# A change to a kernel

A Trainium2 kernel in raw Bass. Each change is traced through the code before it is run; then its result is given, and at the end why.

## The inputs

From the reference program:

~~~python
D_MODEL = 1024
BATCH = 1
SEQ = 512
DEPTH = 1
GRID_W = 64
CTX_LEN = 256
F_GROUPS = 4
F_GROUP_DIM = 128
F_WIDTH = F_GROUPS * F_GROUP_DIM
DN_HEADS = 8
DN_HEAD_DIM = 128
DN_WIDTH = DN_HEADS * DN_HEAD_DIM
DN_CHUNK = 64
SHORT_CONV = 5
N_DIR = 2
N_BRANCH = 2
COL_A = 0
COL_B = COL_A + N_DIR * DN_HEADS
COL_K = COL_B + N_DIR * DN_HEADS
COL_V = COL_K + DN_WIDTH
COL_Q = COL_V + DN_WIDTH
COL_Z = COL_Q + DN_WIDTH
COL_F = COL_Z + DN_WIDTH
COL_G = COL_F + F_WIDTH
IN_COLS = COL_G + N_BRANCH * D_MODEL
PEER_HEADS = 8
PEER_N_KEYS = 128
PEER_EXPERTS = PEER_N_KEYS * PEER_N_KEYS
PEER_KEY_DIM = 256
PEER_TOPK = 16
PEER_TOKEN_BLOCK = 128
N_MOD = 6
DEEPNORM_ALPHA = (2 * DEPTH) ** 0.25
DEEPNORM_BETA = (8 * DEPTH) ** -0.25
LN_EPS = 1e-6
RMS_EPS = 1e-6
L2_EPS = 1e-6
kernel_name = "hybrid_fnet_deltanet_peer_dit_layer"
_drawn_inputs = setup_inputs
def setup_inputs(seed: int = 0) -> dict:
    key = jax.random.key(seed)
    ks = jax.random.split(key, 20)
    def nrm(k, shape, s):
        return jax.random.normal(k, shape, jnp.float32) * s
    dir_shape = (DEPTH, N_DIR, DN_HEADS)
    dt = jnp.exp(jax.random.uniform(ks[9], dir_shape, jnp.float32, math.log(1e-3), math.log(1e-1)))
    return {
        'x': nrm(ks[0], (BATCH, SEQ, D_MODEL), 1.0),
        'c': nrm(ks[1], (BATCH, D_MODEL), 1.0),
        'ctx': nrm(ks[2], (BATCH, CTX_LEN, D_MODEL), 1.0),
        'c_ctx': nrm(ks[3], (D_MODEL,), 1.0),
        'w_ada': nrm(ks[4], (DEPTH, D_MODEL, N_MOD * D_MODEL), 0.5 * D_MODEL ** -0.5),
        'b_ada': nrm(ks[5], (DEPTH, N_MOD * D_MODEL), 0.02),
        'w_in': nrm(ks[6], (DEPTH, D_MODEL, IN_COLS), D_MODEL ** -0.5),
        'conv_w': nrm(ks[7], (DEPTH, SHORT_CONV, 3 * DN_WIDTH), SHORT_CONV ** -0.5),
        'a_log': jnp.log(jax.random.uniform(ks[8], dir_shape, jnp.float32, 1.0, 16.0)),
        'dt_bias': dt + jnp.log(-jnp.expm1(-dt)),
        'dn_norm_w': 1.0 + nrm(ks[10], (DEPTH, DN_HEAD_DIM), 0.02),
        'w_four': nrm(ks[11], (DEPTH, F_WIDTH, D_MODEL), F_WIDTH ** -0.5),
        'w_dn': nrm(ks[12], (DEPTH, DN_WIDTH, D_MODEL), DN_WIDTH ** -0.5),
        'w_out': nrm(ks[13], (DEPTH, D_MODEL, D_MODEL), DEEPNORM_BETA * D_MODEL ** -0.5),
        'ln_g': 1.0 + nrm(ks[14], (DEPTH, 2, D_MODEL), 0.02),
        'ln_b': nrm(ks[15], (DEPTH, 2, D_MODEL), 0.02),
        'peer_w_query': nrm(ks[16], (DEPTH, D_MODEL, PEER_HEADS * PEER_KEY_DIM), D_MODEL ** -0.5),
        'peer_sub_keys': nrm(ks[17], (DEPTH, PEER_HEADS, 2, PEER_N_KEYS, PEER_KEY_DIM // 2),
                             (PEER_KEY_DIM // 2) ** -0.5),
        'peer_u': nrm(ks[18], (DEPTH, PEER_EXPERTS, D_MODEL), D_MODEL ** -0.5),
        'peer_v': nrm(ks[19], (DEPTH, PEER_EXPERTS, D_MODEL), DEEPNORM_BETA * PEER_HEADS ** -0.5),
    }
def setup_inputs(seed=0):
    import zlib
    import numpy as np
    out = dict(_drawn_inputs(seed))
    spreads = {}
    factors = {'ctx': 8.0,
     'c_ctx': 8.0,
     'b_ada': 6.666,
     'a_log': 5.816,
     'dt_bias': 3.064,
     'dn_norm_w': 8.0}
    for name, (base, spread) in spreads.items():
        noise = np.random.default_rng([zlib.crc32(name.encode()), seed]).standard_normal(out[name].shape)
        drawn = base * np.exp(spread * noise) if base else spread * noise
        out[name] = __import__('jax').numpy.asarray(drawn.astype(out[name].dtype))
    for name, factor in factors.items():
        out[name] = (out[name] * factor).astype(out[name].dtype)
    return out
~~~

## The kernel

This version passes the check below. Parts that the changes do not touch are left out, as marked.

~~~python
import math
from contextlib import ExitStack
import numpy as np
import concourse.bass as bass
from concourse import mybir
F32 = mybir.dt.float32
F32R = mybir.dt.float32r
U32 = mybir.dt.uint32
ACT = mybir.ActivationFunctionType
ALU = mybir.AluOpType
AX = mybir.AxisListType
P = 128
D = 1024
KB = D // P
SEQ, CTX, GRID_W = 512, 256, 64
LAT = SEQ // P
CT = CTX // P
NCH = CT + LAT
H = 8
# ... lines 20 to 23 left out
LEVELS = 7
HB = P // 2
FG = 4
# ... lines 27 to 29 left out
RMS_EPS = 1e-6
L2_EPS = 1e-6
FAR = -1.0e30
GTOK = 64
# ... lines 34 to 39 stand in the diff
G_STORE = (0, 2, 4, 5)
GL_PARTS, GQ_PARTS = 2, 3
FACTOR_PARTS = GL_PARTS + GQ_PARTS
T_HEAD = 0
T_F = T_HEAD + 4 * H
T_FOUR = T_F + FG
# ... lines 46 to 53 left out
DT = SEQ - P
# ... lines 55 to 71 left out
RING = 4
# ... lines 73 to 78 left out
C_U = C_ID + P
C_NEG = C_U + 2 * P
C_LVL = C_NEG + 2 * P
C_IDH = C_LVL + LEVELS * HB
# ... lines 83 to 89 stand in the diff
    c = np.zeros((P, C_ALL), np.float32)
    r = np.arange(P)
    c[:, C_ID:C_ID + P] = np.eye(P)
    j, i = r[:, None], r[None, :]
# ... lines 94 to 97 left out
    for lv in range(LEVELS):
# ... lines 99 to 101 left out
        near = -1.0 * (low | low.T) if lv < LEVELS - 1 else np.full((P, P), -1.0)
        c[0:HB, C_LVL + lv * HB:C_LVL + (lv + 1) * HB] = near[0:HB, 0:HB]
        c[HB:P, C_LVL + lv * HB:C_LVL + (lv + 1) * HB] = near[HB:P, HB:P]
    c[:, C_IDH:C_IDH + HB] = r[:, None] % HB == np.arange(HB)
    c[:, C_ONE:C_ONE + P] = 1.0
# ... lines 107 to 118 stand in the diff
    return ap.unsqueeze(len(shape)).to_broadcast([*shape, n])
def rep(ap, n):
    shape = [int(s) for s in ap.shape]
    return ap.unsqueeze(1).to_broadcast([shape[0], n, *shape[1:]])
class Map:
    def __init__(self, nc, at, end):
        self.nc, self.at, self.end = nc, at, end
    def branch(self):
        return Map(self.nc, self.at, self.end)
    def facing(self, other):
        self.at += (other.at - self.at) % LINE
        return self
    def __call__(self, name, shape, dt=F32):
        t = self.nc.alloc_sbuf_tensor_at(name, [P, *shape], dt, offset=self.at)
        self.at += (4 * int(np.prod(shape)) + 31) // 32 * 32
        assert self.at <= self.end, (name, self.at, self.end)
        return t
def layer_kernel(nc, A):
    stack = ExitStack()
    with stack:
        def sem(name):
            return stack.enter_context(nc.semaphore(name))
        def sems(name, n):
            return [sem(f"{name}{i}") for i in range(n)]
        bank = [stack.enter_context(nc.psum_tensor(f"bank{i}", [P, 512], F32)) for i in range(2)]
        pair = stack.enter_context(nc.psum_tensor("pair", [P, D], F32))
        bank += [pair[:, 0:512], pair[:, 512:1024]]
        bank += [stack.enter_context(nc.psum_tensor(f"bank{i}", [P, 512], F32)) for i in range(4, 8)]
        buf = Map(nc, (nc.sbuf_base + 31) // 32 * 32, nc.sbuf_usable_end)
        spent = buf.branch()
        spent.at += 4 * C_U
        cst = buf("cst", [C_ALL])
        raw = buf("raw", [2, KB * P])
        weights = buf.branch()
        w_hi = buf("w_hi", [RING, KB * P], F32R)
        row_first = buf.branch()("row_first", [ADA_FIRST * P])
        w_lo = buf("w_lo", [RING, KB * P], F32R)
        spare = buf.branch()
        hole_i = buf.branch()("hole_i", [KB, SEQ])
        lat_hi = buf("lat_hi", [KB, SEQ], F32R)
        hole_j = buf.branch()("hole_j", [KB, SEQ])
        ada_c = buf.branch()("ada_c", [4, KB * P])
        lat_lo = buf("lat_lo", [KB, SEQ], F32R)
# ... lines 162 to 171 left out
        ident = cst[:, C_ID:C_ID + P]
        ident_h = cst[:, C_IDH:C_IDH + HB]
        ones = cst[:, C_ONE:C_ONE + P]
        iota = cst[:, C_IOTA:C_IOTA + P]
        def u_dir(d):
            return cst[:, C_U + d * P:C_U + (d + 1) * P]
        def neg_dir(d):
            return cst[:, C_NEG + d * P:C_NEG + (d + 1) * P]
        after = buf.branch()
        dn = buf("dn", [H, SEQ])
        buf.facing(weights)
        fou = buf.branch()
# ... lines 184 to 195 left out
        inp = buf.branch()
# ... lines 197 to 209 left out
        cv = buf("cv", [2, SEQ])
        kT = buf("kT", [NCH * P])
        qT = buf("qT", [SEQ])
        vT = buf("vT", [NCH * P])
        kk_diag = buf("kk_diag", [NCH, P])
        sqq = buf("sqq", [SEQ])
        Kn = buf("Kn", [NCH, P])
        kS = buf("kS", [NCH * P])
        Vt = buf("Vt", [NCH, P])
# ... lines 219 to 228 stand in the diff
        St = buf("St", [NDIR, 2, P])
        row = buf("row", [ADA_W])
        fT = buf.branch()("fT", [FG, SEQ])
        dY = buf("dY", [NU, P])
        Lt = buf("Lt", [NCH, P])
        sqo_t = buf("sqo_t", [SEQ])
# ... lines 235 to 242 left out
        fy_hi = ctx_hi[:, :, :].rearrange("p a b -> p (a b)").rearrange("p (a b) -> p a b", a=FG)
        fy_lo = ctx_lo[:, :, :].rearrange("p a b -> p (a b)").rearrange("p (a b) -> p a b", a=FG)
        fou.at += 4 * 2 * KB * CTX
# ... lines 246 to 253 stand in the diff
        ma = low("ma", [3, SEQ])
        assert low.at <= mer.at - 4 * KB * SEQ
        dn_hi = mer("dn_hi", [H, SEQ], F32R)
        dn_lo = mer("dn_lo", [H, SEQ], F32R)
        mg_hi = mer("mg_hi", [KB, SEQ], F32R)
        mg_lo = mer("mg_lo", [KB, SEQ], F32R)
        raw_more = after.branch()("raw_more", [2, KB * P])
        after.at += 4 * 2 * KB * P
        x1_late = after("x1_late", [2, D])
        pst = after.branch()
# ... lines 264 to 268 left out
        pst_end = pst.at
# ... lines 270 to 275 left out
        assert spent.at <= nc.sbuf_base + 4 * C_ONE
        eidT = after("eidT", [3, DT])
        gu = after("gu", [4, DT])
        keys = after.branch()
        found = keys.branch()
        sk = keys("sk", [2 * PH, P])
        qq = keys("qq", [RING, SEQ])
# ... lines 283 to 288 left out
        keys.at = max(keys.at, found.at)
# ... lines 290 to 298 left out
        gs = after.branch()("gs", [2, P, GTOK])
# ... lines 300 to 303 left out
        top = buf.branch()
        top.at = (nc.sbuf_usable_end - 4 * (ROWS + 1) * D) // 32 * 32
        assert max(keys.at, after.at + 4 * 2 * P * GTOK) <= top.at
# ... lines 307 to 314 left out
        assert after.at <= top.at
# ... lines 316 to 331 left out
        mods_done = sem("mods_done")
# ... lines 333 to 370 left out
        xt_done = sem("xt_done")
# ... lines 372 to 384 left out
        sq_sum = sem("sq_sum")
# ... lines 386 to 390 left out
        out_done = sem("out_done")
        gc_st = sem("gc_st")
        dy_ld = sem("dy_ld")
        qts_ld = sem("qts_ld")
        ld_late, ld_gb = sem("ld_late"), sem("ld_gb")
        x1_out = sem("x1_out")
# ... lines 397 to 403 stand in the diff
        mer_mm = sem("mer_mm")
        sig = sem("sig")
        mer_v = sem("mer_v")
# ... lines 407 to 478 left out
        def flat3(t):
            return t.rearrange("p a b -> p (a b)")
        K_LAT, K_CTX, V_LAT, V_CTX, Q_LAT, Z_LAT = range(6)
        P_BANK = (2, 0, 7, 0, 1, 7)
        P_SLOT = (0, 0, 1, 1, 2, 3)
# ... lines 484 to 489 stand in the diff
            nc.tensor.matmul(out, hi, rl, start=False, stop=False)
            return nc.tensor.matmul(out, lo, rh, start=False, stop=stop)
        def w_block(slot, k):
            c = slice(k * P, (k + 1) * P)
            return w_hi[:, slot, c], w_lo[:, slot, c]
        block = stack.enter_context(nc.Block())
        @block.sync
        def _(sp_):
            def load_w(n, slot):
                sp_.dma_start(raw_at(slot), A["w"][n]).then_inc(raw_full[slot], 16)
            def load_ada(m, slot):
                sp_.dma_start(ada[:, slot, :], A["w_ada"][m]).then_inc(ada_full[slot], 16)
            sp_.dma_start(cond[:, :, :], A["cond"]).then_inc(ld_cond, 16)
            sp_.dma_start(b_ada[:, :], A["b_ada"]).then_inc(ld_cond, 16)
            for t in range(NCH):
                src = A["ctx"][t * P:(t + 1) * P, :] if t < CT else A["x"][(t - CT) * P:(t - CT + 1) * P, :]
                sp_.dma_start(xin[:, t, :], src).then_inc(ld_x[t], 16)
                sp_.dma_start(first_ada(t), A["w_ada"][t]).then_inc(ada_in[t // 4], 16)
                if t == 3:
                    sp_.dma_start(cst[:, :], A["cst"]).then_inc(ld_cst, 16)
            sp_.dma_start(ab_w[:, :, :], A["ab_w"]).then_inc(ld_ab, 16)
            sp_.dma_start(dtb[:, :], A["dtb"].partition_broadcast(P)).then_inc(ld_ab, 16)
            sp_.dma_start(alog[:, :], A["alog"].partition_broadcast(P)).then_inc(ld_ab, 16)
            for m in range(NCH, 12):
                sp_.dma_start(first_ada(m), A["w_ada"][m]).then_inc(ada_in[m // 4], 16)
            for m in range(12, ADA_FIRST):
                sp_.dma_start(first_ada(m), A["w_ada"][m]).then_inc(gu_st[m - 12], 16)
            sp_.dma_start(cw[:, :, :], A["cw"]).then_inc(ld_head, 16)
            sp_.dma_start(nrm_w[:, :], A["nrm_w"]).then_inc(ld_head, 16)
# ... lines 519 to 529 left out
            def load_decay_rows(h):
                sp_.dma_start(flat3(dY[:, :, :]), gc_dram[h].partition_broadcast(P)).then_inc(dy_ld, 16)
# ... lines 532 to 565 left out
            mid = (T_OUT - T_F) // 2 - 2
# ... lines 567 to 569 left out
            sp_.wait_ge(part_lo, FG + H)
# ... lines 571 to 645 left out
            for b in range(LAT):
# ... lines 647 to 650 left out
                sp_.dma_start(A["out"][b * P:(b + 1) * P, :], xo[:, b, :]).then_inc(st_out, 16)
            sp_.wait_ge(st_out, LAT * 16)
        @block.scalar
        def _(act):
            def hi(n, i, m, slot):
                act.wait_ge(raw_full[slot % 2], (i * m[0] + m[1]) * 16)
                nc.scalar.copy(w_hi[:, slot, :], raw[:, slot % 2, :]).then_inc(hi_done, 1)
# ... lines 658 to 660 left out
            def first_row(c):
                act.wait_ge(ada_mm, 4 * c + 4)
                nc.scalar.copy(row_first[:, c * ADA_W:(c + 1) * ADA_W], bank[3 + c][:, :]).then_inc(row_done, 1)
# ... lines 664 to 666 left out
            nc.scalar.copy(ab_hi[:, :, :], ab_w[:, :, :]).then_inc(ab_split, 1)
            nc.scalar.activation(expa[:, :], alog[:, :], ACT.Exp).then_inc(gate_act, 1)
            first_row(2)
            for k in range(KB):
                act.wait_ge(mods_done, 1 if k < KB // 2 else 2)
# ... lines 672 to 677 left out
                nc.scalar.copy(lat_hi[:, k, :], hm[:, k % 2, CTX:]).then_inc(hin_hi, 1)
                act.wait_ge(hin_lo, ctx_mod(k))
                nc.scalar.copy(ctx_hi[:, k, :], hm[:, k % 2, 0:CTX]).then_inc(hin_hi, 1)
# ... lines 681 to 688 left out
            nc.scalar.copy(abT[0:32, CTX:], bank[4][0:32, :]).then_inc(ab_split, 1)
            nc.scalar.copy(abT[0:32, 0:CTX], bank[5][0:32, 0:CTX]).then_inc(ab_split, 1)
# ... lines 691 to 701 left out
            def silu_of(n, o):
                dst, a, b = ((kT, CTX, CTX + SEQ), (kT, 0, CTX), (vT, CTX, CTX + SEQ), (vT, 0, CTX), (qT, 0, SEQ))[o]
                act.wait_ge(conv, n * 5 + (o + 1))
                nc.scalar.activation(dst[:, a:b], cv[:, o % 2, 0:b - a], ACT.Silu).then_inc(silu, 1)
            def next_hi(n, j):
                hi(None, n, (2, 3 + j // 2), j)
            def square_q(n):
                act.wait_ge(sq_sum, n)
                act.wait_ge(silu, n * 5 + 5)
                nc.scalar.activation(sqq[:, :], qT[:, :], ACT.Square, scale=math.sqrt(RMS_EPS * P)).then_inc(sq_done, 1)
# ... lines 712 to 715 left out
            def identity_x(n):
                act.wait_ge(mx_mm, n * 14)
                nc.scalar.copy(Xh[:, :, :, :].rearrange("p d c n -> p (d c) n"), rep(ident_h, NU)).then_inc(id_done, 1)
            def identity_xt(n):
                act.wait_ge(xtt_mm, n * 12)
                act.wait_ge(xt_done, n * 18)
                nc.scalar.copy(XTh[:, :, :, :].rearrange("p d c n -> p (d c) n"), rep(ident_h, NU)).then_inc(id_done, 1)
# ... lines 723 to 725 left out
            def diagonal_xt(h):
                act.wait_ge(solve, h * 12)
                act.wait_ge(xt_done, h * 18 + 12)
                for z in range(2):
                    nc.scalar.copy(XT[half(z), :, :, half(z)].rearrange("p d c n -> p (d c) n"),
                                   XTh[half(z), :, :, :].rearrange("p d c n -> p (d c) n")).then_inc(xt_done, 1)
            def silu_z(n):
                act.wait_ge(proj, n * 6 + 6)
                nc.scalar.activation(flat3(dn[:, bass.ds(n, 1), :]), bank[P_BANK[Z_LAT]][:, :], ACT.Silu).then_inc(z_done, 1)
            def keys_lat(n):
                act.wait_ge(turned, n * 4 + 2)
                act.wait_ge(kd_done, n * 3)
                nc.scalar.copy(flat3(Kn[:, CT:NCH, :]), bank[0][:, :]).then_inc(kev, 1)
            def keys_ctx(n):
                act.wait_ge(turned, n * 4 + 4)
                nc.scalar.copy(flat3(Kn[:, 0:CT, :]), bank[6][:, 0:CTX]).then_inc(kev, 1)
# ... lines 742 to 749 left out
            def square_o(h):
                act.wait_ge(o_done, h + 1)
                act.wait_ge(ssqo, h)
                nc.scalar.activation(sqo_t[:, :], bank[2][:, :], ACT.Square, scale=1.0 / math.sqrt(P)).then_inc(sqo, 1)
            def ada_row(h):
                act.wait_ge(ada_mm, h * 4 + (ADA_FIRST + 4))
                nc.scalar.copy(row[:, :], bank[5][:, :]).then_inc(row_done, 1)
            def inverse(h, fin):
                for lv in range(1, LEVELS - 1):
                    for g in range(2):
                        act.wait_ge(xt_done, h * 18 + (2 * (lv - 1) + g + 1))
                        nc.scalar.copy(as_pairs(flat3(W[:, 3 * g:3 * g + 3, :]), lv),
# ... lines 762 to 809 left out
            nc.scalar.copy(gT[0:H * NU, :], bank[6][0:H * NU, 0:P]).then_inc(gate_act, 1)
# ... lines 811 to 834 left out
                next_head(h)
            inverse(H - 1, True)
            def hi_n(q, i=0, per=0):
# ... lines 838 to 843 stand in the diff
                if m == 1:
                    ada_row(H - 1)
                act.wait_ge(f_mm, m + 1)
                nc.scalar.copy(fT[:, m, :], bank[F_BANK[m % 2]][:, :]).then_inc(f_ev, 1)
# ... lines 848 to 859 stand in the diff
                act.wait_ge(f_mm, FG + m + 1)
                nc.scalar.copy(fourT[:, m, :], bank[m % 2][:, :]).then_inc(f_ev, 1)
                if m % 2:
                    hi_n(T_FOUR + RING + m // 2)
            act.wait_ge(part_lo, FG + H)
            x_rows = A["x"].rearrange("(b p) n -> p b n", p=P)
            act.dma_start(x1_late[:, :, :], x_rows[:, 2:4, :]).then_inc(ld_late, 16)
            for i in range(2):
                act.wait_ge(g2_mm, i + 1)
                nc.scalar.copy(g1row[:, i * 512:(i + 1) * 512], bank[6 + i][:, :]).then_inc(g2_ev, 1)
            with act.Fori(0, 2) as i:
                for m in range(4):
                    for t in range(2):
# ... lines 873 to 875 left out
                        hi_n(T_MERGE + RING + 3 * m + t, i, 12)
                    act.wait_ge(mer_v, i * 12 + (3 * m + 3))
                    nc.scalar.copy(mg_hi[:, bass.ds(i * 4 + m, 1), :], ma[:, 2:3, :]).then_inc(mgh, 1)
                    hi_n(T_MERGE + RING + 3 * m + 2, i, 12)
            act.wait_ge(mgl, KB)
            act.dma_start(gb[:, 0, :], A["ln"][0].partition_broadcast(P)).then_inc(ld_gb, 16)
            act.dma_start(gb[:, 1, :], A["ln"][2].partition_broadcast(P)).then_inc(ld_gb, 16)
            for i in range(2):
                act.wait_ge(g2_mm, 2 + i + 1)
                nc.scalar.copy(g2row[:, i * 512:(i + 1) * 512], bank[6 + i][:, :]).then_inc(g2_ev, 1)
            for m in range(2 * KB - 2):
                act.wait_ge(out_mm, m + 1)
                if m == 0:
                    act.dma_start(x1_early[:, :, :], x_rows[:, 0:2, :]).then_inc(ld_late, 16)
                hi_n(T_OUT + RING + m)
            def modulate(dst, src, k):
                nc.scalar.activation(dst, src, ACT.Identity, bias=mods[:, 3 * KB + k, 0:1],
                                     scale=mods[:, 4 * KB + k, 0:1]).then_inc(hin_mod, 1)
            for g in range(KB // 2):
# ... lines 895 to 898 left out
                nc.scalar.copy(lat_hi[:, 2 * g:2 * g + 2, 0:2 * P], h2[:, 2 * g:2 * g + 2, :]).then_inc(hin_hi, 1)
            for t in (2, 3):
                c0 = (t - 2) * P
                for g in range(2):
# ... lines 903 to 906 left out
                    nc.scalar.copy(lat_hi[:, 4 * g:4 * g + 4, t * P:(t + 1) * P],
                                   h2b[:, 4 * g:4 * g + 4, c0:c0 + P]).then_inc(hin_hi, 1)
            for m in range(2):
                hi_n(T_QUERY + 2 + m)
            act.wait_ge(hin_lo, 3 * KB + 4)
            act.wait_ge(part_lo, FG + H + KB // 2)
            act.wait_ge(h2_tok, KB)
            act.dma_start(sk[:, :, :], A["sub_keys"]).then_inc(ld_late, 16)
# ... lines 915 to 922 left out
            with act.Fori(0, 2) as i:
                for j in range(PH):
                    act.wait_ge(q_mm, i * PH + (j + 1))
                    nc.scalar.copy(qq[:, j % RING, :], bank[j % 2][:, :]).then_inc(q_ev, 1)
                    hi_n(T_QUERY + RING + 3 * (j // 2) + j % 2, i, 12)
                    if j % 2:
                        act_u(i, 4, j // 2)
                        hi_n(T_QUERY + RING + 3 * (j // 2) + 2, i, 12)
                    act.wait_ge(tk, i * (PH * TK_N) + max(TK_N * (j - 1), 0))
                    act.wait_ge(s_mm, i * PH + (j + 1))
                    nc.scalar.copy(sc[:, j % 2, :, :].rearrange("p a b -> p (a b)"), bank[4 + j % 2][:, :]).then_inc(s_ev, 1)
            def soft(b):
                for j in range(U_CD[b]):
                    act_u(0, 0, X_CD + sum(U_CD[:b]) + j)
                    hi_n(T_U + RING + sum(U_CD[:b]) + j)
# ... lines 938 to 941 left out
            nc.scalar.copy(bank[5][:, 0:P], iota).then_inc(e_free, 1)
# ... lines 943 to 954 left out
            def gate_block(i, j, first):
                act.wait_ge(gs_st[j], i * (16 * G_PARTS))
                for w in range(GTOK // 8):
# ... lines 958 to 967 left out
                    nc.scalar.copy(w_hi[:, n % RING, :], raw_at(raw_slot(n))).then_inc(hi_done, 1)
# ... lines 969 to 975 left out
            def act_c(i, y):
                act.wait_ge(cf_done, i + (y + 1))
                nc.scalar.copy(c_hi[:, y % 4, :], cf[:, y % 2, :]).then_inc(ch, 1)
            for x in range(X_END, PK):
# ... lines 980 to 982 left out
                if x == PK - 4:
                    act.dma_start(gb2[:, 0, :], A["ln"][1].partition_broadcast(P)).then_inc(ld_gb, 16)
                    act.dma_start(gb2[:, 1, :], A["ln"][3].partition_broadcast(P)).then_inc(ld_gb, 16)
# ... lines 986 to 1013 left out
        def _(pool):
# ... lines 1015 to 1041 left out
            def add_squares(f):
                pool.wait_ge(sqo, f + 1)
                pool.wait_ge(sq_done, f + 1)
                nc.gpsimd.tensor_add(sqo_t[:, :], sqo_t[:, :], sqq[:, :]).then_inc(sq_sum, 1)
            def inverse(h, fin):
# ... lines 1047 to 1049 left out
                pool.wait_ge(xt_done, h * 18 + 2)
# ... lines 1051 to 1088 left out
            def early_low(g):
                pool.wait_ge(hin_hi, 2 * KB + g + 1)
                nc.gpsimd.tensor_sub(lat_lo[:, 2 * g:2 * g + 2, 0:2 * P], h2[:, 2 * g:2 * g + 2, :],
                                     lat_hi[:, 2 * g:2 * g + 2, 0:2 * P].bitcast(F32)).then_inc(part_lo, 1)
# ... lines 1093 to 1154 left out
        def _(dve):
# ... lines 1156 to 1175 left out
            def scales(a, b):
                return nc.vector.scalar_tensor_tensor(
                    mods[:, a:b, :], bank[7][:, 2 * a:2 * b].rearrange("p (a b) -> p a b", b=2), 1.0,
                    bc(b_ada[:, a:b], 2), ALU.add, ALU.add).then_inc(mods_done, 1)
            def modulate_ctx(k):
                dve.wait_ge(mods_done, 1 if k < KB // 2 else 2)
# ... lines 1182 to 1240 left out
            def conv_of(h, o):
# ... lines 1242 to 1244 left out
                dst = cv[:, o % 2, 0:n_row * row].rearrange("p (r n) -> p r n", r=n_row)
# ... lines 1246 to 1298 left out
            def first_masked(n, g):
                dve.wait_ge(lt, (n + 1) * (NG + NCH))
                for z in range(2):
                    nc.vector.tensor_tensor(W[half(z), 3 * g:3 * g + 3, :], Lt[half(z), 3 * g:3 * g + 3, half(z)],
                                            rep(cst[half(z), C_LVL:C_LVL + HB], 3), ALU.mult).then_inc(mask_t, 1)
            def first_transposed(n, g):
# ... lines 1305 to 1307 left out
                nc.vector.tensor_tensor(xt_v, xt_v, as_pairs(flat3(W[:, 3 * g:3 * g + 3, :]), 0), ALU.add).then_inc(xt_done, 1)
# ... lines 1309 to 1323 left out
            def gate_output(f):
                dve.wait_ge(z_done, f + 1)
                dve.wait_ge(sqo, f + 1)
                o_h = flat3(dn[:, bass.ds(f, 1), :])
                nc.vector.scalar_tensor_tensor(o_h, bank[2][:, :], nrm_w[:, 0:1], o_h, ALU.mult, ALU.mult).then_inc(out_done, 1)
            def scale_output(f):
                dve.wait_ge(rbc_mm, f + 1)
                dve.wait_ge(out_done, f * 2 + 1)
                o_h = flat3(dn[:, bass.ds(f, 1), :])
                nc.vector.tensor_tensor(o_h, o_h, bank[1][:, :], ALU.mult).then_inc(out_done, 1)
            def modulation(h):
                dve.wait_ge(row_tr, h + 3)
                nc.vector.tensor_tensor(mods[:, bass.ds(h * 4 + ADA_FIRST, 4), :],
                                        bank[6][:, 0:8].rearrange("p (a b) -> p a b", b=2),
                                        bc(b_ada[:, bass.ds(h * 4 + ADA_FIRST, 4)], 2), ALU.add).then_inc(mods_done, 1)
            def inverse(h, fin):
# ... lines 1340 to 1342 left out
                for lv in range(1, LEVELS):
                    level_mask = rep(cst[:, C_LVL + lv * HB:C_LVL + (lv + 1) * HB], 3)
# ... lines 1345 to 1359 left out
                    for g in range(2):
# ... lines 1361 to 1366 left out
                        if lv < LEVELS - 1:
                            xt_v = pairs(XTh, lv, 3 * g, 3)
                            nc.vector.tensor_tensor(xt_v, xt_v, as_pairs(new, lv), ALU.add).then_inc(xt_done, 1)
                            continue
                        nc.vector.tensor_copy(XT[half(0), 1, 3 * g:3 * g + 3, half(1)],
                                              new[half(0), :].rearrange(b4, b=HB)).then_inc(xt_done, 1)
                        nc.vector.tensor_copy(XT[half(1), 0, 3 * g:3 * g + 3, half(0)],
                                              new[half(1), :].rearrange(b4, b=HB)).then_inc(xt_done, 1)
# ... lines 1375 to 1389 left out
            def new_state(h, s, d):
                dve.wait_ge(kdv, h * 10 + (2 * s + d + 1))
                if s == 0:
                    nc.vector.tensor_copy(St[:, d, 0, :], bank[3 + d][:, 0:P]).then_inc(state, 1)
                else:
                    dve.wait_ge(state, h * 10 + (2 * (s - 1) + d + 1))
# ... lines 1396 to 1401 stand in the diff
                    conv_on = more and 1 <= s <= 4
                    tap = conv_of(n, s - 1) if conv_on else None
                    if s:
                        for d in range(NDIR):
                            residual(h, s, d)
                    if more:
# ... lines 1408 to 1419 left out
                    if more:
# ... lines 1421 to 1436 left out
                    if s == 0:
                        if more:
                            decay(n, range(8, NU))
                        if fin:
# ... lines 1441 to 1446 stand in the diff
                            tap(3)
                        if s == 3:
                            decay_sums(n)
# ... lines 1450 to 1483 left out
                inverse(h, True)
                scan(h, True, True)
            inverse(H - 1, True)
# ... lines 1487 to 1505 stand in the diff
            dve.wait_ge(mods_done, H + 2)
# ... lines 1507 to 1513 stand in the diff
                    nc.vector.tensor_tensor(ma[:, 0, :], sg[:, 0, :], fourT[:, bass.ds(i * 4 + m, 1), :].rearrange("p o n -> p (o n)"),
                                            ALU.mult).then_inc(mer_v, 1)
                    dve.wait_ge(sig, i * 8 + (2 * m + 2))
# ... lines 1517 to 1524 left out
            def norm(dst, src, after_, n_after, gains):
# ... lines 1526 to 1536 left out
                for t in range(LAT):
                    nc.vector.tensor_scalar(dst[:, t, :], src[:, t, :], mv[:, t, 0:1], rstd[:, t:t + 1],
                                            ALU.subtract, ALU.mult).then_inc(ln_out, 1)
                n_gain = 2 * LAT
                for t in range(LAT):
                    dve.wait_ge(ln_out, NCH + LAT + t + 1)
                    nc.vector.tensor_tensor(dst[:, t, :], dst[:, t, :], gains[:, 0, :], ALU.mult).then_inc(ln_gain, 1)
                for t in range(LAT):
                    dve.wait_ge(ln_gain, n_gain + t + 1)
                    nc.vector.tensor_tensor(dst[:, t, :], dst[:, t, :], gains[:, 1, :], ALU.add).then_inc(ln_bias, 1)
# ... lines 1547 to 1594 left out
            dve.wait_ge(ld_late, 48)
# ... lines 1596 to 1851 left out
        def _(pe):
            mm, transpose = nc.tensor.matmul, nc.tensor.transpose
# ... lines 1854 to 1872 left out
            def turn_in(k):
# ... lines 1874 to 1876 left out
                for t in range(NCH):
                    dst = bank[2 + k % 2][:, t * P:(t + 1) * P] if t < CT else bank[k % 2][:, (t - CT) * P:(t - CT + 1) * P]
# ... lines 1879 to 1905 left out
            pe.wait_ge(mods_done, 1)
# ... lines 1907 to 1913 left out
            def project(n, o, blocks):
                j = P_SLOT[o]
                xh, xl, size = (ctx_hi, ctx_lo, CTX) if o in (K_CTX, V_CTX) else (lat_hi, lat_lo, SEQ)
                for k in blocks:
                    if k == 0:
                        pe.wait_ge(split_done, n * 4 + (j + 1))
                        if o == K_LAT and n > 1:
                            pe.wait_ge(out_done, n * 2 - 3)
                        if o == Q_LAT and n > 1:
                            pe.wait_ge(out_done, n * 2 - 2)
# ... lines 1924 to 1933 left out
            def key_products(n, chunks):
                pe.wait_ge(silu, n * 5 + 2)
                pe.wait_ge(mods_done, n + 2)
                for c in chunks:
                    kc = kT[:, c * P:(c + 1) * P]
                    dst = bank[5][:, (c - CT) * P:(c - CT + 1) * P] if c >= CT else bank[6][:, c * P:(c + 1) * P]
# ... lines 1940 to 1964 left out
            def inverse(h, fin):
                for lv in range(1, LEVELS):
# ... lines 1967 to 1976 left out
                    if lv == 2 and fin:
                        pe.wait_ge(sq_sum, h)
# ... lines 1979 to 1994 left out
                    for g in range(2):
# ... lines 1996 to 2003 left out
                        else:
                            pe.wait_ge(xt_done, h * 18 + (2 * (lv - 1) + g + 1))
# ... lines 2006 to 2024 left out
            def scan(h, fin, fill):
                first = True
                for s in range(NCH):
# ... lines 2028 to 2030 left out
                    if s == CT:
# ... lines 2032 to 2034 left out
                        else:
                            pe.wait_ge(out_done, h * 2 - 1)
# ... lines 2037 to 2049 left out
                    for d in range(NDIR):
# ... lines 2051 to 2053 left out
                        elif d == 0:
                            pe.wait_ge(xt_done, h * 18 + 18)
                        rhs = Rd[:, d, :] if s else Vt[:, c, :]
                        mm(bank[3 + d][:, 0:P], XT[:, 1 - d, c, :], rhs, start=True, stop=True).then_inc(solve, 1)
# ... lines 2058 to 2104 left out
            def fourier_fill(h):
                blocks = [(m, k) for m in range(FG) for k in range(KB)]
                counts = [2] * 6 + [2, 1, 2] * 4
                ends = [sum(counts[:i + 1]) for i in range(len(counts))]
                def fill(s, slot):
                    i = 3 * s + slot
                    if (s, slot) == (0, 0):
                        pe.wait_ge(xt_done, h * 18 + 18)
                    if (s, slot) == (4, 0):
                        pe.wait_ge(row_done, h + (ADA_FIRST * P // ADA_W + 1))
                    for m, k in blocks[ends[i] - counts[i]:ends[i]]:
                        if k == 0:
                            pe.wait_ge(split_done, T_F + m + 1)
                            if m >= 2:
                                pe.wait_ge(f_ev, m - 1)
                        last = mm3(bank[F_BANK[m % 2]][:, :], *w_block(m, k), lat_hi[:, k, :], lat_lo[:, k, :], k == 0,
# ... lines 2121 to 2138 left out
            for d in range(NDIR):
                v = gall[:, :].rearrange("p (a d c) -> p d a c", d=NDIR, c=2)[:, d]
                o = bank[5][:, 0:H * NU].rearrange("p (a d c) -> p d a c", d=NDIR, c=2)[:, d]
                mm(o, u_dir(d), v, start=True, stop=True).then_inc(gate_mm, 1)
            mm(bank[5][:, H * NU:2 * H * NU], ones, gall[:, :], start=True, stop=True).then_inc(gate_mm, 1)
# ... lines 2144 to 2156 left out
            inverse(0, False)
            scan(0, False, next_head(0, False))
            for h in range(1, H - 1):
                inverse(h, True)
# ... lines 2161 to 2200 stand in the diff
            def spread_row(i):
                pe.wait_ge(diag_done, i + 1)
                pe.wait_ge(g2_ev, 2 * i)
# ... lines 2204 to 2210 stand in the diff
                    for t in range(3):
                        n = 3 * m + t
                        pe.wait_ge(split_done, i * 12 + (T_MERGE + n + 1))
                        if 4 * i + m >= 2:
# ... lines 2215 to 2220 left out
            def out_block(t, k, slot):
                c = slice(t * P, (t + 1) * P)
                for lhs, rhs in ((mg_hi, w_hi), (mg_lo, w_hi), (mg_hi, w_lo)):
                    for i in range(2):
                        last = mm(bank[2 * t + i][:, :], lhs[:, k, c], rhs[:, slot, i * 512:(i + 1) * 512],
# ... lines 2226 to 2257 left out
            def turned_rows(dst, t, ks):
                for z, k in enumerate(ks):
                    last = transpose(dst[:, z * P:(z + 1) * P], xn[:, t, k * P:(k + 1) * P], ident)
# ... lines 2261 to 2303 left out
            pe.wait_ge(part_lo, FG + H + KB // 2)
            for i in range(2):
                for j in range(PH):
# ... lines 2307 to 2322 left out
                    if j == 0:
                        pe.wait_ge(ld_late, 64)
# ... lines 2325 to 2381 left out
def lay_out(x, c, ctx, c_ctx, w_ada, b_ada, w_in, conv_w, a_log, dt_bias, dn_norm_w, w_four, w_dn,
# ... lines 2383 to 2388 left out
        return np.ascontiguousarray(t, dtype=f).reshape(-1, P, KB * P)
# ... lines 2390 to 2403 left out
    cst, dft = constants()
# ... lines 2405 to 2436 left out
~~~

## The check

Each version is built for the chip and then run in the instruction-level simulator with its race detector on. The run must end, and the outputs must be finite and agree with the reference within bounds. A version can fail by a data race, a semaphore race, a deadlock, NaN or inf, wrong values, a read of memory that it has not written, or a refusal by the build. The simulator fills memory that was never written with NaN and refuses most reads of bytes that still belong to an earlier tile.

## Change 1, to the kernel above

~~~diff
--- before.py
+++ after.py
@@ -34,6 +34,7 @@
 TK_N = 24
 CD_N, CD_EXP = 56, 48
 V_LOAD = 8
+RADIX = SEQ // P
 LINE = 512
 N_IT = PK // (2 * V_LOAD) - 1
 G_PARTS = 4
@@ -83,7 +84,7 @@
 C_ONE = C_IDH + P
 C_IOTA = C_ONE + P
 C_DFT = C_IOTA + P
-C_SEL = C_DFT + 2 * P
+C_SEL = C_DFT + 3 * P
 C_ALL = C_SEL + 2
 ADA_G = 4
 def constants():
@@ -107,12 +108,12 @@
     c[:, C_IOTA:C_IOTA + P] = r[None, :]
     a = 2 * np.pi * ((j * i) % P) / P
     c[:, C_DFT:C_DFT + P] = np.cos(a) / math.sqrt(P)
-    c[:, C_DFT + P:C_SEL] = np.sin(a) / math.sqrt(P)
+    c[:, C_DFT + P:C_DFT + 2 * P] = np.sin(a) / math.sqrt(P)
+    c[:, C_DFT + 2 * P:C_SEL] = c[:, C_DFT:C_DFT + P]
     c[:, C_SEL:] = r[:, None] % (P // ADA_G) == np.arange(2)
-    t = np.arange(SEQ)
-    b = 2 * np.pi * ((t[:, None] * t[None, :]) % SEQ) / SEQ
-    dft = np.stack([np.cos(b) / math.sqrt(SEQ), -np.sin(b) / math.sqrt(SEQ)])
-    dft = dft.reshape(2, LAT, P, SEQ).transpose(2, 0, 1, 3).astype(np.float32)
+    near, out = np.arange(P), np.arange(RADIX)[:, None] + RADIX * np.arange(P)[None, :]
+    b = 2 * np.pi * ((near[:, None, None] * out[None]) % SEQ) / SEQ
+    dft = np.stack([np.cos(b) / math.sqrt(SEQ), -np.sin(b) / math.sqrt(SEQ)], axis=1).astype(np.float32)
     return c, np.ascontiguousarray(dft)
 def bc(ap, n):
     shape = [int(s) for s in ap.shape]
@@ -219,10 +220,12 @@
         Kd = buf("Kd", [NU, P])
         att = buf("att", [2, NDIR, 2 * P])
         XT = buf("XT", [NDIR, NCH, P])
+        solved = buf.branch()
         Xh = buf("Xh", [NDIR, NCH, HB])
         XTh = buf("XTh", [NDIR, NCH, HB])
         T = buf("T", [NCH, HB])
         W = buf("W", [NCH, HB])
+        qTs_at = buf.at
         qTs = buf("qTs", [2, NDIR, 2 * P])
         Rd = buf("Rd", [NDIR, P])
         Vn = buf("Vn", [NDIR, P])
@@ -246,8 +249,10 @@
         fourT = fou("fourT", [KB, SEQ])
         mer = fou.branch().facing(weights)
         fou.at += 4 * FG * SEQ
-        fab = fou("fab", [FG, LAT, 2 * P])
-        dft = fou("dft", [2, LAT, SEQ])
+        fab = fou("fab", [FG, RADIX, 2 * P])
+        odd = solved("odd", [FG, 2 * P])
+        dft = solved("dft", [2, RADIX, P])
+        assert solved.at <= qTs_at
         low = after.branch()
         low.at += 4 * H * SEQ
         sg = low("sg", [2, SEQ])
@@ -397,7 +402,7 @@
         f_mm = sem("f_mm")
         f_ev = sem("f_ev")
         fab_mm = sem("fab_mm")
-        fab_ev = sem("fab_ev")
+        four_v = sem("four_v")
         fy_mm = sem("fy_mm")
         part_hi = sem("part_hi")
         part_lo = sem("part_lo")
@@ -484,6 +489,8 @@
         P_KIND = (0, 0, 1, 1, 2)
         P_FREED = (0, 0, 0, 2, 2, 3)
         F_BANK = (0, 7)
+        def by_rest(positions):
+            return positions.rearrange("p (r s) -> p s r", s=RADIX)
         XTT_BANK = (0, 7)
         def mm3(out, hi, lo, rh, rl, start, stop):
             nc.tensor.matmul(out, hi, rh, start=start, stop=False)
@@ -838,6 +845,8 @@
                 depth = 2 if q < T_RAW else RAW
                 act.wait_ge(raw_full[raw_slot(q)], i * (per // depth * 16) + raw_loads(q) * 16)
                 nc.scalar.copy(w_hi[:, q % RING, :], raw_at(raw_slot(q))).then_inc(hi_done, 1)
+            act.wait_ge(xt_done, 18 * H)
+            act.dma_start(dft[:, :, :, :], A["dft"]).then_inc(ld_late, 16)
             act.wait_ge(att_done, 4 * H)
             act.wait_ge(mx_mm, 14 * H)
             for m in range(FG):
@@ -848,12 +857,18 @@
                 if m < 2:
                     hi_n(T_F + RING + m)
             square_o(H - 1)
-            act.dma_start(dft[:, :, :, :], A["dft"]).then_inc(ld_late, 16)
-            for m in range(2, FG):
-                hi_n(T_F + RING + m)
+            act.wait_ge(sq_sum, H)
+            for m in range(FG):
+                act.wait_ge(fab_mm, 2 * m + 1)
+                nc.scalar.copy(fab[:, FG - 1 - m, 2, :], bank[3 + 2 * (m % 2)][:, 0:2 * P]).then_inc(f_ev, 1)
+                act.wait_ge(fab_mm, 2 * m + 2)
+                nc.scalar.copy(flat3(fab[:, FG - 1 - m, 0:2, :]), bank[4 + 2 * (m % 2)][:, :]).then_inc(f_ev, 1)
+                if m % 2:
+                    hi_n(T_F + RING + 2 + m // 2)
             for m in range(FG):
                 act.wait_ge(fy_mm, m + 1)
-                nc.scalar.copy(fy_hi[:, m, :], bank[F_BANK[m % 2]][:, :]).then_inc(part_hi, 1)
+                nc.scalar.copy(by_rest(fy_hi[:, m, :]),
+                               bank[F_BANK[m % 2]][:, :].rearrange("p (s r) -> p s r", s=RADIX)).then_inc(part_hi, 1)
             for m in range(H):
                 nc.scalar.copy(dn_hi[:, m, :], dn[:, m, :]).then_inc(part_hi, 1)
             for m in range(KB):
@@ -1396,6 +1411,14 @@
                     nc.vector.scalar_tensor_tensor(St[:, d, s % 2, :], St[:, d, (s - 1) % 2, :],
                                                    one(egl, h, unit(d, walk(d)[s])), bank[3 + d][:, 0:P],
                                                    ALU.mult, ALU.add).then_inc(state, 1)
+            def fold(m):
+                near, far = fT[:, m, 0:2 * P], fT[:, m, 2 * P:SEQ]
+                dve.wait_ge(f_ev, m + 1)
+                nc.vector.tensor_sub(odd[:, m, :], near, far).then_inc(four_v, 1)
+                nc.vector.tensor_add(near, near, far).then_inc(four_v, 1)
+                dve.wait_ge(four_v, 3 * m + 2)
+                nc.vector.tensor_add(fT[:, m, 2 * P:3 * P], fT[:, m, 0:P], fT[:, m, P:2 * P])
+                nc.vector.tensor_sub(fT[:, m, 3 * P:SEQ], fT[:, m, 0:P], fT[:, m, P:2 * P]).then_inc(four_v, 1)
             def scan(h, fin, more):
                 n = h + 1
                 for s in range(NCH):
@@ -1441,6 +1464,8 @@
                             scale_output(h - 1)
                     if s == (3 if more else 5):
                         modulation(h)
+                    if not more and s in (2, 3, 5):
+                        fold((2, 3, 5).index(s))
                     if more:
                         if s in (1, 2, 3):
                             tap(2)
@@ -1487,19 +1512,22 @@
             scan(H - 1, True, False)
             nc.vector.tensor_scalar(mods[:, 4 * KB:5 * KB, :], mods[:, 4 * KB:5 * KB, :], 1.0, None,
                                     ALU.add).then_inc(mods_done, 1)
+            fold(FG - 1)
             gate_output(H - 1)
-            for e in range(2 * FG):
-                if e == 1:
-                    dve.wait_ge(sq_sum, H)
-                if e == 4:
+            dve.wait_ge(sq_sum, H)
+            for m in range(FG):
+                if m == 2:
                     output_norms(H - 1, bank[1][:, 0:LAT])
-                dve.wait_ge(fab_mm, e + 1)
-                nc.vector.tensor_copy(flat3(fab[:, e // 2, 2 * (e % 2):2 * (e % 2) + 2, :]),
-                                      bank[3 + e % 4][:, :]).then_inc(fab_ev, 1)
+                back, second = FG - 1 - m, bank[3 + 2 * (m % 2)][:, 2 * P:4 * P]
+                dve.wait_ge(f_ev, FG + 2 * m + 1)
+                nc.vector.tensor_add(fab[:, back, 3, :], fab[:, back, 2, :], second)
+                nc.vector.tensor_sub(fab[:, back, 2, :], fab[:, back, 2, :], second).then_inc(four_v, 1)
             scale_output(H - 1)
             for m in range(FG):
                 dve.wait_ge(part_hi, m + 1)
-                nc.vector.tensor_sub(fy_lo[:, m, :], bank[F_BANK[m % 2]][:, :], fy_hi[:, m, :].bitcast(F32)).then_inc(part_lo, 1)
+                nc.vector.tensor_sub(by_rest(fy_lo[:, m, :]),
+                                     bank[F_BANK[m % 2]][:, :].rearrange("p (s r) -> p s r", s=RADIX),
+                                     by_rest(fy_hi[:, m, :].bitcast(F32))).then_inc(part_lo, 1)
             for m in range(H):
                 dve.wait_ge(part_hi, FG + m + 1)
                 nc.vector.tensor_sub(dn_lo[:, m, :], dn[:, m, :], dn_hi[:, m, :].bitcast(F32)).then_inc(part_lo, 1)
@@ -1507,7 +1535,7 @@
             for i in range(2):
                 nc.vector.tensor_tensor(diag[i].rearrange("p (b n) -> p b n", n=P), rep(ident, KB),
                                         bc(mods[:, (2 + 3 * i) * KB:(3 + 3 * i) * KB, 0], P), ALU.mult).then_inc(diag_done, 1)
-            dve.wait_ge(f_ev, FG + KB)
+            dve.wait_ge(f_ev, 3 * FG + KB)
             with dve.Fori(0, 2) as i:
                 for m in range(4):
                     dve.wait_ge(sig, i * 8 + (2 * m + 1))
@@ -2161,40 +2189,48 @@
                 scan(h, True, next_head(h, True))
             inverse(H - 1, True)
             scan(H - 1, True, fourier_fill(H - 1))
-            dft_c = cst[:, C_DFT:C_DFT + 2 * P]
-            for e in range(2 * FG):
-                if e == 4:
+            dft_c, dft_s = cst[:, C_DFT:C_DFT + 2 * P], cst[:, C_DFT + P:C_SEL]
+            for m in range(FG):
+                if m == 1:
+                    pe.wait_ge(mods_done, H + 2)
+                if m == 2:
                     pe.wait_ge(sq_sum, H)
                     square_sums(sqo_t, bank[1][:, 0:LAT]).then_inc(ssqo, 1)
-                pe.wait_ge(f_ev, e // 2 + 1)
-                if e >= 4:
-                    pe.wait_ge(fab_ev, e - 3)
-                if e == 3:
-                    pe.wait_ge(mods_done, H + 2)
+                if m >= 2:
+                    pe.wait_ge(four_v, 3 * FG + m - 1)
+                    pe.wait_ge(f_ev, FG + 2 * (m - 1))
+                dst = bank[3 + 2 * (m % 2)]
+                pe.wait_ge(four_v, 3 * m + 1)
+                mm(dst[:, 0:2 * P], odd[:, m, 0:P], dft_c, start=True, stop=True)
+                mm(dst[:, 2 * P:4 * P], odd[:, m, P:2 * P], dft_s, start=True, stop=True).then_inc(fab_mm, 1)
+                dst = bank[4 + 2 * (m % 2)]
+                pe.wait_ge(four_v, 3 * m + 3)
                 for b in range(2):
-                    t = 2 * (e % 2) + b
-                    last = mm(bank[3 + e % 4][:, b * 256:(b + 1) * 256], fT[:, e // 2, t * P:(t + 1) * P], dft_c,
-                              start=True, stop=True)
+                    last = mm(dst[:, b * 2 * P:(b + 1) * 2 * P], fT[:, m, (2 + b) * P:(3 + b) * P], dft_c, start=True,
+                              stop=True)
                 last.then_inc(fab_mm, 1)
             spread_norms(H - 1)
             pe.wait_ge(ld_late, 16)
             for m in range(FG):
-                pe.wait_ge(fab_ev, 2 * m + 2)
+                pe.wait_ge(four_v, 3 * FG + m + 1)
+                pe.wait_ge(f_ev, FG + 2 * (m + 1))
                 if m >= 2:
                     pe.wait_ge(part_lo, m - 1)
-                for e in range(2):
-                    for t in range(LAT):
-                        last = mm(bank[F_BANK[m % 2]][:, :], fab[:, m, t, e * P:(e + 1) * P], dft[:, e, t, :],
-                                  start=e + t == 0, stop=e == 1 and t == LAT - 1)
+                for s, cos_at, sin_at in ((0, 0, 0), (1, 2, 3), (2, 1, 1), (3, 3, 2)):
+                    dst = bank[F_BANK[m % 2]][:, s * P:(s + 1) * P]
+                    mm(dst, fab[:, FG - 1 - m, cos_at, 0:P], dft[:, 0, s, :], start=True, stop=False)
+                    last = mm(dst, fab[:, FG - 1 - m, sin_at, P:2 * P], dft[:, 1, s, :], start=False, stop=True)
                 last.then_inc(fy_mm, 1)
-            pe.wait_ge(part_lo, FG)
-            pe.wait_ge(out_done, H * 2)
             for m in range(KB):
                 if m % 2 == 0:
                     pe.wait_ge(split_done, T_FOUR + m // 2 + 1)
+                if m == 1:
+                    pe.wait_ge(out_done, H * 2)
                 if m >= 2:
-                    pe.wait_ge(f_ev, FG + m - 1)
+                    pe.wait_ge(f_ev, 3 * FG + m - 1)
                 for k in range(FG):
+                    if m == 0 and k in (0, FG - 1):
+                        pe.wait_ge(part_lo, FG - 1 if k == 0 else FG)
                     last = mm3(bank[m % 2][:, :], *w_block(m // 2, (m % 2) * FG + k), fy_hi[:, k, :], fy_lo[:, k, :],
                                k == 0, k == FG - 1)
                 last.then_inc(f_mm, 1)
@@ -2204,7 +2240,7 @@
                 for b in range(2):
                     mm(bank[6 + b][:, :], ones, diag[i][:, b * 512:(b + 1) * 512], start=True, stop=True).then_inc(g2_mm, 1)
             pe.wait_ge(part_lo, FG + H)
-            pe.wait_ge(f_ev, FG + KB)
+            pe.wait_ge(f_ev, 3 * FG + KB)
             spread_row(0)
             for i in range(2):
                 for m in range(4):
~~~

### Trace

1. The hunks in order.
- `RADIX = 4`. `C_DFT` grows from 2P to 3P columns, so `cst` gains 512 bytes per partition.
- `constants()`: the third DFT block repeats the cosines. `dft` becomes [P, 2, 4, P].
- `odd` and `dft` move to the branch `solved`, over `Xh`, `XTh`, `T`, `W`. `fab` stays in `fou`.
- Semaphore `fab_ev` becomes `four_v`. `by_rest` is added.
- ACT: the `dft` DMA is earlier, the fab copies move here with `f_ev`, and fy_hi is written strided.
- DVE: `fold(m)` in the last scan, the combine step on banks 3 and 5, and a strided fy_lo.
- PE: new matmuls into banks 3 to 6, fy in four column groups, and later waits on `part_lo` and `out_done`. The final `f_ev` total changes.

2. Is the arithmetic right? Position n = near + 128t and output k = s + 4r. The factor is e^(-2πi·near·k/512)·(-i)^(ts). With z = A - iB:
- s=0 needs z0+z1+z2+z3, and s=2 needs z0-z1+z2-z3.
- s=1 needs (A0-B1) - i(B0+A1), and s=3 needs (A0+B1) - i(B0-A1), where 0 and 1 index the odd parts x0-x2 and x1-x3.

`odd` is near minus far over 2P columns, so it holds both odd parts. `dft_c` is [cos, sin] and gives [A0, B0]. `dft_s` is [sin, cos] and gives [B1, A1]. fab 3 is the sum [A0+B1, B0+A1]; fab 2 is the difference [A0-B1, B0-A1]. The table entry `(1, 2, 3)` takes A0-B1 and B0+A1, and `(3, 3, 2)` takes A0+B1 and B0-A1. Both match. Entries 0 and 1 use fT columns 2P:3P and 3P:4P, the sum and the difference of the folded halves. This closes.

3. Layout of the result. `dft[:, e, s, r]` is built from `out = s + 4r` with `stack(axis=1)`, giving [P, 2, 4, P]. PSUM column s·128 + r goes to position 4r + s through `by_rest`, "p (r s) -> p s r". ACT and DVE use the same view, and the lo path bitcasts fy_hi before it. Scaling is unchanged. The new compute operands are three-dimensional at most, and each DVE operation takes at most one PSUM tensor. Legal.

4. Do `odd` and `dft` fit? They take 4096 + 4096 = 8192 bytes. Xh 3072, XTh 3072, T 1536 and W 1536 make 9216, so `solved.at <= qTs_at` holds. `odd` covers Xh and 1024 bytes of XTh. `dft` covers the rest of XTh, T and 512 bytes of W.

5. Are those bytes free? The DMA is issued after `act.wait_ge(xt_done, 18 * H)`. Of the last six increments of a head, four are the level-6 copies of the final product into XT, and the other two follow the last ACT reads of XTh. The level-6 products precede those copies by data. `fold` writes `odd` only after `f_ev`, which ACT raises after that wait and `mx_mm, 14 * H`, the count by which `identity_x` frees Xh. Pool's and PE's inner lines are left out, but these are the counts the printed code uses to free the buffers.

6. Can `fold` deadlock the scan? Fill block ends are 2,4,6,8,10,12,14,15,17,19,20,22,24,25,27,29,30,32. f_mm for m=0 (8 blocks) is at s=1 slot 0; m=1 (16) at s=2 slot 2; m=2 (24) at s=4 slot 0; m=3 at s=5 slot 2. Folds are at s=2, 3, 5 and after the scan, each later than its product. ACT raises f_ev only after `att_done, 4 * H`. PE already needs `f_ev >= 1` at s=2 slot 2 for m=2, so that count had to be reachable without PE passing that slot. The producer of `att_done` is left out; if it were DVE after s=2, `fold(0)` would block. The name points to values needed from s=2 on, so that is unlikely but not shown. fold(2) at s=5 follows `modulation(h)`, whose `row_tr` needs ACT's `ada_row(H - 1)` at m=1, before f_ev 2. No cycle appears.

7. Inside `fold`: m=0 gives four_v 1 (odd), 2 (near), wait 2, then 3. The next two operations read near after the wait, and overwrite far, whose readers have finished. The add into 2P:3P has no increment, but the later sub does. The Trainium skill's TensorE page calls ACT and DVE strict FIFO, so the later completion stands for the earlier one. The combine step reads fab 2 and then rewrites it in place, in an operation that itself reads fab 2.

8. Banks 3 to 6. m=0 writes 3 and 4, m=1 writes 5 and 6. m=1 waits `mods_done, H + 2`: two `scales` plus eight modulations is 10 = H+2, so bank 6 is read and `row` has left bank 5. m=2 rewrites bank 3 after `four_v >= 13` and `f_ev >= 6`: both ACT copies of m=0 and DVE's combine. m=3 needs 14 and 8, correct. The ACT read of bank 3 (0:2P) and DVE's read of its other half could collide under the Trainium skill's PSUM bank rule, but DVE waits `f_ev, FG + 2 * m + 1`, raised by that very copy.

9. Are fab's bytes free when ACT writes them? The first write needs fab_mm 1, issued on PE after the scan, and `sq_sum, H`, so Pool's read of sqq is done. From the printed sizes fab falls around Vt, Kd, att and XT, below `solved`, if ctx directly precedes the head buffers; whatever stands between only lifts `solved` further. dn_hi and dn_lo over fab are written after fy_mm 4. Closed as far as placement is printed.

10. Progress after the scan. ACT: square_o, sq_sum, fab_mm 1 to 8. DVE: combine m=0,1, then `output_norms` at m=2, whose sums PE issues before its m=2 waits. PE's fy m=0 waits 13 and f_ev 6; m=3 waits 16 and f_ev 12. All totals are reached: four_v 12 + 4, f_ev 4 + 8 + 8 = 20 = `3 * FG + KB`. The hi_n order T_F+RING+2, +3 is kept.

11. fy groups share a bank: each start=True clears the bank's bits only after the previous column group has stopped, so no open sum is harmed. Reuse for m>=2 waits part_lo m-1.

12. The fourier output loop: bank 0 at m=0 waits part_lo 3, covering fy m=2's read of bank 0; k=3 waits 4. Bank 1 at m=1 waits `out_done, H * 2`, after scale_output. dn's ACT copy follows fy_mm 4, which needs part_lo 2, which DVE raises after scale_output. Closed.

13. Space: 512 bytes more shift everything equally under the `facing` asserts. The sum against `top.at` cannot be formed from printed lines.

14. No fault found. The riskiest new access is `fold` and `dft` over the solve buffers, closed by `act.wait_ge(xt_done, 18 * H)` and `mx_mm, 14 * H`. The residual doubts are the unseen producer of `att_done` and the space limit. The forecast is a pass.

Verdict before the run: it passes the check (chance of passing: 82 in 100).

### Result

The version passed the check. It also gave the right result on a Trainium2 chip.

## Why change 1 passed

A near version failed with a data race:

~~~text
PsumBankConflict: PSUM bank conflict (core 0): Activation READ(bank0) and the earlier PE WRITE(bank0) both use PSUM bank 0, partitions 0-31, and nothing orders them: the earlier instruction is PE instruction #3901 and engine Activation is only synchronized with PE instructions through #3890.
Prior Instruction I-14779 :  PE Matmult out=[dt.float32@bank0_set:[[512, 128], [1, 512]]] in=[dt.float32r@ctx_hi_70_set:[[2048, 128], [1, 512]], dt.float32r@w_lo_53_set:[[4096, 128], [1, 128]]] start_tensor_calc=False stop_tensor_calc=False tile_size=(128, 128) tile_position=(0, 0) 
[cut]
~~~

From that version to this one:

~~~diff
--- before.py
+++ after.py
@@ -2230,6 +2230,6 @@
                     pe.wait_ge(f_ev, 3 * FG + m - 1)
                 for k in range(FG):
-                    if m == 0:
-                        pe.wait_ge(part_lo, k + 1)
+                    if m == 0 and k in (0, FG - 1):
+                        pe.wait_ge(part_lo, FG - 1 if k == 0 else FG)
                     last = mm3(bank[m % 2][:, :], *w_block(m // 2, (m % 2) * FG + k), fy_hi[:, k, :], fy_lo[:, k, :],
                                k == 0, k == FG - 1)
~~~

The place most easily broken is bank 0 at the start of the fourT products. `F_BANK = (0, 7)` puts the fy sums of m=0 and m=2 in bank 0, and the first fourT product also writes `bank[m % 2]`, bank 0.

This version waits `part_lo` for `FG - 1`, which is 3, before k=0. DVE raises that third count only after `dve.wait_ge(part_hi, m + 1)` at m=2, so ACT's copy and DVE's subtraction have both left bank 0. At k=3 the wait for 4 covers the last `fy_lo` block.

The near version waited `k + 1`, so 1 at k=0. PE had already waited for `part_lo` 2 before fy m=3, so the blocks of m=0 and m=1 were known finished, but not m=2's. The message names a PE write to bank 0 from `ctx_hi`, over which `fy_hi` lies, and `w_lo`, with start and stop False. That is the third matmul of `mm3`, so a k before the last. ACT was synchronized through #3890. Eight matmuls of fy m=3 and three of k=0 make #3901, if only matmuls are numbered there. The ACT read is then likely the `fy_hi` copy of m=2; the message does not name it.

The deciding rule is the message's: two engines on one bank and the same partitions with nothing ordering them. The Trainium skill's PSUM page says the same by bank and quadrant.

The trace in hindsight. The forecast was right. Step 12 decided it: "waits part_lo 3, covering fy m=2's read of bank 0" is the line whose absence failed the near version, though step 14 ranked the `fold` and `dft` overlay as riskier. The recounted numbers of steps 4, 6, 8 and 10 hold.

Step 13 is false in "under the `facing` asserts": `facing` only moves `self.at`, and the assert stands in `__call__`. Nor does everything shift: `top.at` is set from `nc.sbuf_usable_end`.

Step 6's producer of `att_done` and step 9's placement of `fab` rested on left-out lines. Step 8 did not name who last read banks 3 and 4 in the scan. The run settles that none of these failed, and that the layout fits, the space sum step 13 left open; the correct chip result was for this version only.

To carry over. When a per-block wait guards the operands of a product, check that its first count, or a wait already passed before it, also covers every earlier reader of the PSUM bank the product overwrites, not only the block it consumes.
